# A change to a kernel

A Trainium2 kernel in Tile. Each change is traced through the code before it is run; then its result is given, and at the end why.

## The inputs

From the reference program:

~~~python
D_MODEL = 1024
BATCH = 1
SEQ = 256
DEPTH = 1
DEC_BATCH = 1
DEC_SEQ = 1024
PAST_LEN = 512
GRID_W = 64
MIX_WIDTH = D_MODEL
H_A = 4
DK_A = MIX_WIDTH // 8
DV_A = MIX_WIDTH // 8
H_B = 4
D_HEAD_B = MIX_WIDTH // 16
D_FF = ((8 * D_MODEL // 3 + 127) // 128) * 128
HGRN_CHUNK = 32
Q_BLOCK = 128
ROPE_THETA = 10000.0
N_MOD = 9
EPS = 1e-6
kernel_name = "hymba_hgrn2_diffattn_macaron_dit_step"
_drawn_inputs = setup_inputs
def setup_inputs(seed: int = 0) -> dict:
    key = jax.random.key(seed)
    ks = jax.random.split(key, 24)
    f32 = jnp.float32
    def nrm(k, shape, s=1.0):
        return s * jax.random.normal(k, shape, f32)
    mix_in = 3 * H_A * DK_A + 2 * H_A * DV_A + 3 * H_B * 2 * D_HEAD_B
    mix_out = H_A * DV_A + H_B * 2 * D_HEAD_B
    return {
        "x_prompt": nrm(ks[0], (BATCH, SEQ, D_MODEL)),
        "x_sample": nrm(ks[1], (DEC_BATCH, DEC_SEQ, D_MODEL)),
        "c": nrm(ks[2], (DEC_BATCH, D_MODEL)),
        "cache_attn_k": nrm(ks[3], (DEC_BATCH, DEPTH, PAST_LEN, H_B, 2, D_HEAD_B)),
        "cache_attn_v": nrm(ks[4], (DEC_BATCH, DEPTH, PAST_LEN, H_B, 2 * D_HEAD_B), 0.5),
        "state_hgrn": nrm(ks[5], (DEC_BATCH, DEPTH, 2, H_A, DK_A, DV_A), 0.5),
        "c_ctx": nrm(ks[6], (D_MODEL,)),
        "w_ada": nrm(ks[7], (DEPTH, D_MODEL, N_MOD * D_MODEL), 0.5 * D_MODEL ** -0.5),
        "b_ada": nrm(ks[8], (DEPTH, N_MOD * D_MODEL), 0.02),
        "norm_ffn1": 1.0 + nrm(ks[9], (DEPTH, D_MODEL), 0.05),
        "w_ffn1_in": nrm(ks[10], (DEPTH, D_MODEL, 2 * D_FF), D_MODEL ** -0.5),
        "w_ffn1_out": nrm(ks[11], (DEPTH, D_FF, D_MODEL), D_FF ** -0.5),
        "norm_mix": 1.0 + nrm(ks[12], (DEPTH, D_MODEL), 0.05),
        "w_mix_in": nrm(ks[13], (DEPTH, D_MODEL, mix_in), D_MODEL ** -0.5),
        "w_mix_out": nrm(ks[14], (DEPTH, mix_out, D_MODEL), mix_out ** -0.5),
        "hgrn_lb_logits": nrm(ks[15], (DEPTH + 1, H_A * DK_A), 0.5),
        "hgrn_out_norm": 1.0 + nrm(ks[16], (DEPTH, DV_A), 0.05),
        "attn_q_norm": 1.0 + nrm(ks[17], (DEPTH, D_HEAD_B), 0.05),
        "attn_k_norm": 1.0 + nrm(ks[18], (DEPTH, D_HEAD_B), 0.05),
        "attn_lambda": nrm(ks[19], (DEPTH, 4, D_HEAD_B), 0.1),
        "attn_subln": 1.0 + nrm(ks[20], (DEPTH, 2 * D_HEAD_B), 0.05),
        "norm_ffn2": 1.0 + nrm(ks[21], (DEPTH, D_MODEL), 0.05),
        "w_ffn2_in": nrm(ks[22], (DEPTH, D_MODEL, 2 * D_FF), D_MODEL ** -0.5),
        "w_ffn2_out": nrm(ks[23], (DEPTH, D_FF, D_MODEL), D_FF ** -0.5),
    }
def setup_inputs(seed=0):
    import zlib
    import numpy as np
    out = dict(_drawn_inputs(seed))
    spreads = {}
    factors = {'cache_attn_k': 5.979,
     'cache_attn_v': 4.99,
     'state_hgrn': 8.0,
     'norm_ffn1': 7.363,
     'hgrn_out_norm': 7.363,
     'attn_q_norm': 8.0,
     'attn_lambda': 8.0,
     'attn_subln': 5.978,
     'norm_ffn2': 7.132}
    for name, (base, spread) in spreads.items():
        noise = np.random.default_rng([zlib.crc32(name.encode()), seed]).standard_normal(out[name].shape)
        drawn = base * np.exp(spread * noise) if base else spread * noise
        out[name] = __import__('jax').numpy.asarray(drawn.astype(out[name].dtype))
    for name, factor in factors.items():
        out[name] = (out[name] * factor).astype(out[name].dtype)
    return out
~~~

## The kernel

This version passes the check below. Parts that the changes do not touch are left out, as marked.

~~~python
from collections import deque
from contextlib import ExitStack
import numpy as np
import concourse.bass as bass
import concourse.tile as tile
from concourse import mybir
F32 = mybir.dt.float32
F32R = mybir.dt.float32r
U8 = mybir.dt.uint8
AF = mybir.ActivationFunctionType
ALU = mybir.AluOpType
AX = mybir.AxisListType
PSUM = bass.MemoryType.PSUM
DRAM = bass.MemoryType.DRAM
P = 128
D = 1024
KD = D // P
NS, NP, NC = 1024, 256, 512
NT = NS + NP
TT = NT // P
FF = 2816
NF = FF // P
EPS = 1e-6
LAM_INIT = 0.2
CH = [(0, 512), (512, 512), (1024, 256)]
COND = [0, 0, 1]
FGROUPS = [(f, f + 1) for f in range(0, NF, 2)]
def sub(a, off, dims):
    return bass.AP(tensor=a.tensor, offset=a.offset + off,
                   ap=[list(a.ap[0])] + [list(d) for d in dims])
class Engine:
    def __init__(self, tc, eng):
        self.tc, self.eng, self.pinned = tc, eng, False
    def __getattr__(self, name):
        f = getattr(self.eng, name)
        def call(*a, **k):
            r = f(*a, **k)
            if self.pinned and r is not None:
                self.tc.keep_in_program_order(r)
            return r
        return call
class Engines:
    def __init__(self, tc):
        for n in ("tensor", "vector", "scalar", "gpsimd", "sync"):
            setattr(self, n, Engine(tc, getattr(tc.nc, n)))
    def pin(self, *names):
        for n in ("tensor", "vector", "scalar", "gpsimd", "sync"):
            getattr(self, n).pinned = n in names
class Kern:
    def __init__(self, tc, ins, outs):
        self.tc, self.nc, self.i, self.o = tc, Engines(tc), ins, outs
        self.wq, self.wready, self.side = deque(), deque(), []
        self.h, self.hgen = [None] * 3, [None] * 3
    def pool(self, name, space=None, side=None):
        kw = {} if space is None else {"space": space}
        if space != DRAM:
            kw["reuse_waits"] = "tile"
        if side is not None:
            kw["side"] = side
        return self.tc.tile_pool(name=name, bufs=1, **kw)
    def bank(self, name, cols=512, ps=None):
        pool, bufs = ps or self.ps
        t = pool.tile([P, 512], F32, tag="b", bufs=bufs, name=name)
        return t[:, :cols]
    def wload(self):
        nc = self.nc
        src, name = self.wq.popleft()
        shape = list(src.shape)
        raw = self.wp.tile(shape, F32, tag="wr", bufs=2, name=name + "r")
        nc.sync.dma_start(raw, src)
        hi = self.wp.tile(shape, F32R, tag="wh", bufs=4, name=name + "h")
        nc.scalar.copy(hi, raw)
        lo = self.wp.tile(shape, F32R, tag="wl", bufs=4, name=name + "l")
        nc.gpsimd.tensor_tensor(lo, raw, hi.bitcast(F32), op=ALU.subtract)
        self.wready.append((hi, lo))
    def ahead(self, n):
        while len(self.wready) < n and self.wq:
            self.wload()
    def wpop(self):
        self.ahead(1)
        return self.wready.popleft()
    def wcols(self, w, k0, nk, col, m, name):
        self.wq.append((w[0, k0 * P:(k0 + nk) * P, col:col + m].rearrange("(k p) m -> p k m", p=P), name))
    def tick(self):
        for g in list(self.side):
            if next(g, self) is self:
                self.side.remove(g)
    def finish(self, g):
        if g in self.side:
            for _ in g:
                pass
            self.side.remove(g)
    def finish_all(self):
        while self.side:
            self.tick()
    def mm3(self, out, pairs):
        nc = self.nc
        n = len(pairs)
        for j, (sh, sl, mh, ml) in enumerate(pairs):
            nc.tensor.matmul(out, sh, mh, start=j == 0, stop=False)
            nc.tensor.matmul(out, sh, ml, start=False, stop=False)
            nc.tensor.matmul(out, sl, mh, start=False, stop=j == n - 1)
    def setup(self, cp, tp):
        nc, i = self.nc, self.i
        cc = tp.tile([16, P], F32, tag="cc", bufs=1, name="cc")
        nc.scalar.dma_start(cc[0:8, :], i["c"].rearrange("o (r c) -> (o r) c", c=P))
        nc.scalar.dma_start(cc[8:16, :], i["c_ctx"].rearrange("(r c) -> r c", c=P))
        self.ident = cp.tile([P, P], F32, name="ident")
        nc.sync.dma_start(self.ident, i["c_ident"])
        self.ones = cp.tile([P, P], F32, name="ones")
        nc.gpsimd.memset(self.ones, 1.0)
        self.nh = cp.tile([P, 8], F32, name="nh")
        nc.gpsimd.memset(self.nh, -0.5)
        vec = tp.tile([104, P], F32, tag="vec", bufs=1, name="vec")
# ... lines 115 to 118 left out
        cs = tp.tile([16, P], F32, tag="cs", bufs=1, name="cs")
# ... lines 120 to 122 left out
        self.cst = cp.tile([P, KD, 2, 16], F32, name="cst")
# ... lines 124 to 127 left out
        self.vt = cp.tile([P, 104], F32, name="vt")
        nc.vector.tensor_copy(self.vt, pv)
        dl = cp.tile([P, 4], F32, name="dl")
        nc.vector.tensor_tensor(dl, self.vt[:, 96:100], self.vt[:, 100:104], op=ALU.subtract)
        tau = cp.tile([P, 4], F32, name="tau")
        nc.scalar.activation(tau, dl, AF.Tanh, scale=0.5)
        self.c0 = cp.tile([P, 4], F32, name="c0")
        nc.vector.tensor_scalar(self.c0, tau, 0.25, 0.75, op0=ALU.mult, op1=ALU.add)
        self.c1 = cp.tile([P, 4], F32, name="c1")
        nc.vector.tensor_scalar(self.c1, tau, -0.25, 0.25, op0=ALU.mult, op1=ALU.add)
        self.c1n = cp.tile([P, 4], F32, name="c1n")
        nc.vector.tensor_scalar(self.c1n, tau, 0.25, -0.25, op0=ALU.mult, op1=ALU.add)
        self.mt = [cp.tile([P, KD, 2], F32, name=f"mt{j}") for j in range(9)]
        self.sv = {}
        self.cp = cp
    def ada(self, tp, j, bufs):
        nc, i = self.nc, self.i
        ws = []
        def load(k):
            w = tp.tile([P, D], F32, tag="wada", bufs=bufs, name=f"wada{j}_{k}")
            nc.sync.dma_start(w, i["w_ada"][0, k * P:(k + 1) * P, j * D:(j + 1) * D])
            ws.append(w)
# ... lines 150 to 160 left out
        m = tp.tile([P, 256], F32, tag="wada", bufs=bufs, name=f"mada{j}")
# ... lines 162 to 169 left out
        if j in (1, 4, 7):
            s = self.cp.tile([P, KD, 2], F32, name=f"sv{j}")
# ... lines 172 to 176 left out
    def ada_block(self, tp, hp, b):
        nc, i = self.nc, self.i
        if b == 2:
            w = [hp.tile([P, KD, 256], F32, tag=t, name=f"wadb{t}") for t in ("hh2", "hl2")]
        else:
            w = hp.tile([P, 2, KD, 256], F32, tag=("hl1", "hh1")[b % 2], name=f"wadb{b}")
# ... lines 183 to 195 left out
        m = tp.tile([P, P], F32, tag="mada", bufs=2, name=f"madb{b}")
# ... lines 197 to 202 left out
        if b == 0:
            self.sv[0] = self.cp.tile([P, KD, 2], F32, name="sv1")
# ... lines 205 to 207 left out
    def load_x(self, c, rows):
        o, n = CH[c]
        self.rows[c] = rows
        for t, r in enumerate(rows):
            src = self.i["x_sample"][0][o + t * P:o + (t + 1) * P, :] if c < 2 else \
                self.i["x_prompt"][0][t * P:(t + 1) * P, :]
            self.nc.sync.dma_start(r, src)
    def x_sq(self, tp, c):
        ms = self.ms[c] = self.cp.tile([P, 2, 4], F32, name=f"ms{c}")
        for t, r in enumerate(self.rows[c]):
            for h in range(2):
                sq = tp.tile([P, 512], F32, tag="t", bufs=7, name=f"sqin{c}_{t}_{h}")
                self.nc.scalar.activation(sq, r[:, h * 512:(h + 1) * 512], AF.Square, accum_out=ms[:, h, t:t + 1])
    def x_T(self, xp, c):
        nc = self.nc
        n = CH[c][1]
        xt = self.x[c] = xp.tile([P, KD, n], F32, tag=f"x{c}", name=f"x{c}")
        for d in range(KD):
            b = self.bank(f"xt{c}_{d}", n)
            for t, r in enumerate(self.rows[c]):
                nc.tensor.transpose(b[:, t * P:(t + 1) * P], r[:, d * P:(d + 1) * P], self.ident)
            if d % 2 or c == 1:
                nc.vector.tensor_copy(xt[:, d], b)
            else:
                nc.scalar.copy(xt[:, d], b)
    def sumsq(self, tp, c, d):
        nc = self.nc
        n = CH[c][1]
        h = d // 4
        if d % 4 == 0:
            acc = tp.tile([P, n], F32, tag="t", bufs=7, name=f"sacc{c}_{h}")
            nc.scalar.activation(acc, self.x[c][:, d], AF.Square)
            self.acc[c] = [acc] if h == 0 else self.acc[c] + [acc]
        else:
            sq = tp.tile([P, n], F32, tag="t", bufs=7, name=f"sq{c}_{d}")
            nc.scalar.activation(sq, self.x[c][:, d], AF.Square)
            (nc.vector if h else nc.gpsimd).tensor_tensor(self.acc[c][h], self.acc[c][h], sq, op=ALU.add)
    def norm(self, tp, hp, c, which, ms=None, spill=None, step=4, lag=2):
# ... lines 246 to 259 left out
        m = tp.tile([P, 4], F32, tag="nm", bufs=2, name=f"nm{which}_{c}")
        nc.vector.tensor_scalar(m[:, :nt], ms[:, :nt], 1.0 / D, EPS, op0=ALU.mult, op1=ALU.add)
        r = tp.tile([P, 4], F32, tag="nr", bufs=2, name=f"nr{which}_{c}")
        nc.gpsimd.tensor_tensor(r[:, :nt], m[:, :nt], self.nh[:, :nt], op=ALU.pow)
        dg = tp.tile([P, nt, P], F32, tag="t", bufs=7, name=f"ndg{which}_{c}")
# ... lines 265 to 269 left out
        rb = self.bank(f"rb{which}_{c}", n)
        nc.tensor.matmul(rb, self.ones, dg.rearrange("p a b -> p (a b)"), start=True, stop=True)
        hi = hp.tile([P, KD, n], F32R, tag=f"hh{c}", name=f"hh{which}_{c}")
        lo = hp.tile([P, KD, n], F32R, tag=f"hl{c}", name=f"hl{which}_{c}")
        self.h[c] = hi, lo
        if not which:
            yield
        s, sh = self.sv[which], self.mt[3 * which]
        cd = COND[c]
        for d in range(KD):
            t = tp.tile([P, n], F32, tag="t", bufs=7, name=f"nt{which}_{c}_{d}")
            nc.vector.tensor_tensor(t, self.x[c][:, d], rb, op=ALU.mult)
            nc.scalar.activation(t, t, AF.Identity, scale=s[:, d, cd:cd + 1], bias=sh[:, d, cd:cd + 1])
            if d % 2:
                nc.vector.tensor_copy(hi[:, d], t)
                nc.vector.tensor_tensor(lo[:, d], t, hi[:, d].bitcast(F32), op=ALU.subtract)
            else:
                nc.scalar.copy(hi[:, d], t)
                nc.gpsimd.tensor_tensor(lo[:, d], t, hi[:, d].bitcast(F32), op=ALU.subtract)
            if d % step == step - 1 and d < KD - 1:
                yield
        if spill is not None:
            nc.sync.dma_start(spill[c], self.x[c])
    def start_norm(self, c, g):
        self.hgen[c] = g
        self.side.append(g)
    def need(self, c):
        if self.hgen[c] is not None:
            self.finish(self.hgen[c])
            self.hgen[c] = None
        return self.h[c]
    def ffn_units(self, win, wout, name):
        for fs in FGROUPS:
            for f in fs:
                self.wcols(win, 0, KD, f * P, P, f"{name}g{f}")
                self.wcols(win, 0, KD, FF + f * P, P, f"{name}u{f}")
            for f in fs:
                self.wq.append((wout[0, f * P:(f + 1) * P, :], f"{name}o{f}"))
    def ffn(self, tp, gp, g, name, done):
        nc = self.nc
        gt = {}
        def part_in(f, c, wg, wu):
# ... lines 312 to 315 left out
            s = tp.tile([P, n], F32, tag="t", bufs=7, name=f"{name}s{f}_{c}")
# ... lines 317 to 320 left out
            v = tp.tile([P, n], F32, tag="t", bufs=7, name=f"{name}v{f}_{c}")
            nc.vector.tensor_tensor(v, s, pu, op=ALU.mult)
            gh = gp.tile([P, n], F32R, tag=f"gh{f % 2}_{c}", name=f"{name}gh{f}_{c}")
            nc.scalar.copy(gh, v)
            gl = gp.tile([P, n], F32R, tag=f"gl{f % 2}_{c}", name=f"{name}gl{f}_{c}")
# ... lines 326 to 328 left out
        def part_out(fs, c, wo, last):
            n = CH[c][1]
            for d in range(KD):
                po = self.bank(f"{name}po{fs[0]}_{c}_{d}", n)
                ds = slice(d * P, (d + 1) * P)
                self.mm3(po, [(w[0][:, ds], w[1][:, ds], gt[f, c][0], gt[f, c][1]) for f, w in zip(fs, wo)])
                xx = self.x[c][:, d]
                nc.vector.scalar_tensor_tensor(xx, po, g[:, d, COND[c]:COND[c] + 1], xx, op0=ALU.mult, op1=ALU.add)
                if last:
                    done(c, d)
                if d % (2 if last else 4) == 1:
                    self.tick()
        for fs in FGROUPS[:-1]:
# ... lines 342 to 348 left out
            for c in range(3):
                part_out(fs, c, wo, False)
                if c == 0:
                    self.ahead(2)
# ... lines 353 to 361 left out
        wo = [self.wpop() for f in fs]
        part_out(fs, 0, wo, True)
        for c in range(1, 3):
            part_in(fs[1], c, wg, wu)
        self.ahead(2)
        for c in range(1, 3):
            part_out(fs, c, wo, True)
    def scratch(self, dp):
        self.v_d = dp.tile([P, TT, 512], F32, name="v_d")
        self.gs_d = dp.tile([P, TT, 512], F32, name="gs_d")
        self.va_d = dp.tile([P, TT, 512], F32, name="va_d")
        self.q_d = [dp.tile([P, 4, NT], F32, name=f"q_d{j}") for j in range(2)]
        self.k_d = [dp.tile([P, 4, 512 + NT], F32, name=f"k_d{j}") for j in range(2)]
        self.mo_d = [dp.tile([P, KD, NT], F32, name=f"mo_d{j}") for j in range(2)]
    def mix_consts(self, mp):
        nc, i = self.nc, self.i
        mf = self.apj.tile([P, 7, 64], F32, tag="qy", bufs=3, name="mf")
        nc.sync.dma_start(mf, i["c_mask"])
        self.mask0 = mp.tile([P, 64], F32, name="mask0")
        nc.vector.tensor_copy(self.mask0, mf[:, 0])
        self.mask = mp.tile([P, 6, 64], U8, name="mask")
        nc.vector.tensor_copy(self.mask, mf[:, 1:7])
        self.gam = mp.tile([P, P], F32, name="gam")
        nc.sync.dma_start(self.gam, i["hgrn_out_norm"][0].partition_broadcast(P))
        self.qg = mp.tile([P, 64], F32, name="qg")
        nc.sync.dma_start(self.qg, i["attn_q_norm"][0].partition_broadcast(P))
        nc.vector.tensor_scalar(self.qg, self.qg, -0.125, None, op0=ALU.mult)
        self.kg = mp.tile([P, 64], F32, name="kg")
        nc.sync.dma_start(self.kg, i["attn_k_norm"][0].partition_broadcast(P))
    def load_rope(self, mp, isk):
        self.rope = mp.tile([P, 2, 8, 64], F32, tag="rope", bufs=1, name=f"rope{isk}")
        self.nc.sync.dma_start(self.rope, self.i["c_rope"])
        r3 = self.rope.rearrange("p a t e -> p (a t) e")
        self.nc.gpsimd.tensor_tensor(r3, r3, sub(self.kg if isk else self.qg, 0, [(0, 16), (1, 64)]), op=ALU.mult)
    def tok_units(self, col, name):
        for kh in range(2):
            self.wcols(self.i["w_mix_in"], 4 * kh, 4, col, 256, f"{name}w{kh}")
    def proj_tok(self, name, emit):
        w = [self.wpop(), self.wpop()]
        for pr in range(TT // 2):
            for _ in self.proj_pair(w, name, emit, pr):
                self.tick()
            if pr == 0:
                self.ahead(2)
    def proj_pair(self, w, name, emit, pr):
        b = self.bank(f"{name}b{pr}")
        for j in range(2):
            t = 2 * pr + j
            hh, hl = self.need(t // 4)
            sl = slice(t % 4 * P, (t % 4 + 1) * P)
            self.mm3(b[:, j * 256:(j + 1) * 256],
                     [(hh[:, k, sl], hl[:, k, sl], w[k // 4][0][:, k % 4], w[k // 4][1][:, k % 4])
# ... lines 414 to 420 left out
    def proj_T(self, name, emit):
        w = self.wpop()
        for c, (o, n) in enumerate(CH):
            hh, hl = self.need(c)
            b = self.bank(f"{name}b{c}", n)
            self.mm3(b, [(w[0][:, k], w[1][:, k], hh[:, k], hl[:, k]) for k in range(KD)])
            emit(c, o, n, b)
            self.tick()
            if c == 0:
                self.ahead(3)
    def proj_v(self, ap, hp):
        nc = self.nc
        def emit(pr, b):
            st = ap.tile([P, 2, 256], F32, tag="s2", bufs=3, name=f"hv{hp}_{pr}")
            nc.scalar.copy(st.rearrange("p a b -> p (a b)"), b)
            nc.sync.dma_start(self.v_d[:, 2 * pr:2 * pr + 2, hp * 256:(hp + 1) * 256], st)
        self.proj_tok(f"hi{hp}", emit)
    def proj_g(self, ap, hp):
        nc = self.nc
        def emit(pr, b):
            st = ap.tile([P, 2, 256], F32, tag="s2", bufs=3, name=f"hg{hp}_{pr}")
            f = st.rearrange("p a b -> p (a b)")
            nc.scalar.activation(f, b, AF.Silu)
            nc.gpsimd.tensor_tensor(f.rearrange("p (a b) -> p a b", a=4), f.rearrange("p (a b) -> p a b", a=4),
                                    sub(self.gam, 0, [(0, 4), (1, P)]), op=ALU.mult)
            nc.sync.dma_start(self.gs_d[:, 2 * pr:2 * pr + 2, hp * 256:(hp + 1) * 256], st)
        self.proj_tok(f"hg{hp}", emit)
    def proj_av(self, ap, g):
        nc = self.nc
        def emit(pr, b):
            st = ap.tile([P, 2, 256], F32, tag="s2", bufs=3, name=f"av{g}_{pr}")
            nc.scalar.copy(st.rearrange("p a b -> p (a b)"), b)
            nc.sync.dma_start(self.va_d[:, 2 * pr:2 * pr + 2, g * 256:(g + 1) * 256], st)
            if pr == 4:
                nc.sync.dma_start(self.o["new_attn_v"][0, 0].rearrange("(t p) h e -> p t (h e)", p=P)
                                  [:, :, g * 256:(g + 1) * 256], st)
        return f"av{g}", emit
    def qk_T(self, ap, y, dst, g, col, name):
        nc = self.nc
# ... lines 460 to 464 left out
        hi = ap.tile([P, 512], F32R, tag="hl", bufs=4, name=name + "hi")
        nc.scalar.copy(hi, b)
        lo = ap.tile([P, 512], F32R, tag="hl", bufs=4, name=name + "lo")
        nc.vector.tensor_tensor(lo, b, hi.bitcast(F32), op=ALU.subtract)
        for s, d in ((hi, dst[0]), (lo, dst[1])):
            nc.sync.dma_start(d[:, 2 * g:2 * g + 2, col:col + 256], s.bitcast(F32).rearrange("p (a b) -> p a b", a=2))
    def proj_qk(self, ap, g, isk):
# ... lines 472 to 474 left out
        def emit(pr, b):
            n = f"{nm}{g}_{pr}"
            b3 = b.rearrange("p (a b) -> p a b", a=8)
            sq = ap.tile([P, 512], F32, tag="s2", bufs=3, name=n + "sq")
            nc.scalar.activation(sq, b, AF.Square)
            m = ap.tile([P, 8], F32, tag="qm", bufs=2, name=n + "m")
            nc.vector.reduce_sum(m, sq.rearrange("p (a b) -> p a b", a=8), axis=AX.X)
            nc.vector.tensor_scalar(m, m, 1.0 / 64, EPS, op0=ALU.mult, op1=ALU.add)
            r = ap.tile([P, 8], F32, tag="qr", bufs=2, name=n + "r")
            nc.gpsimd.tensor_tensor(r, m, self.nh, op=ALU.pow)
            yield
            y = ap.tile([P, 512], F32, tag="qy", bufs=3, name=n + "y")
# ... lines 487 to 494 left out
            if pr < 4:
                t2 = ap.tile([P, 512], F32, tag="s2", bufs=3, name=n + "t")
# ... lines 497 to 507 left out
            if isk:
                self.qk_T(ap, y, self.k_d, g, 512 + 256 * pr, n)
            else:
                self.qk_T(ap, y, self.q_d, g, 256 * pr, n)
        return f"{nm}{g}", emit
    def cache_k(self, ap):
        nc = self.nc
        src = self.i["cache_attn_k"][0, 0].rearrange("(t p) h m e -> p t (h m e)", p=P)
        for g in range(2):
            for pr in range(2):
                y = ap.tile([P, 512], F32, tag="qy", bufs=3, name=f"ck{g}_{pr}")
                nc.sync.dma_start(y.rearrange("p (a b) -> p a b", a=2),
                                  src[:, 2 * pr:2 * pr + 2, g * 256:(g + 1) * 256])
                yield
                self.qk_T(ap, y, self.k_d, g, 256 * pr, f"ck{g}_{pr}")
    def hgrn_units(self, hd):
        for col, nm in ((hd * P, "wq"), (1024 + hd * P, "wf"), (1536 + hd * P, "wb")):
            self.wcols(self.i["w_mix_in"], 0, KD, col, P, f"h{hd}{nm}")
    def hgrn_q(self, gp, hd):
        q = gp.tile([P, NT], F32, tag="I", bufs=2, name=f"h{hd}q")
        self.proj_T(f"h{hd}wq", lambda c, o, n, b: self.nc.scalar.copy(q[:, o:o + n], b))
        return q
    def hgrn_in(self, ap, gp, hd, q):
        nc = self.nc
        n_ = f"h{hd}"
        A = gp.tile([P, 2, NT], F32, tag="A", name=n_ + "A")
        B = gp.tile([P, 2, NT], F32, tag="B", name=n_ + "B")
        pr = gp.tile([P, 2, NT], F32, tag="P1", name=n_ + "P1")
        def e_f(dr):
            def e(c, o, n, b):
                t = ap.tile([P, n], F32, tag="s2", bufs=3, name=f"{n_}t{dr}_{c}")
                nc.scalar.activation(t, b, AF.Tanh, scale=0.5)
                nc.vector.tensor_scalar(pr[:, dr, o:o + n], t, self.c1[:, hd:hd + 1], self.c0[:, hd:hd + 1],
                                        op0=ALU.mult, op1=ALU.add)
                nc.gpsimd.tensor_scalar(A[:, dr, o:o + n], t, self.c1n[:, hd:hd + 1], self.c1[:, hd:hd + 1],
                                        op0=ALU.mult, op1=ALU.add)
                nc.vector.tensor_tensor(B[:, 1 - dr, o:o + n], q[:, o:o + n], pr[:, dr, o:o + n], op=ALU.mult)
            return e
        self.proj_T(n_ + "wf", e_f(0))
        self.proj_T(n_ + "wb", e_f(1))
        return A, B, q, pr
    def hgrn(self, ap, gp, hd, arrs):
        nc = self.nc
        A, B, q, pr = arrs
        n_ = f"h{hd}"
        groups = [(0, 4), (4, 8), (8, 10)]
        sc = gp.tile([P, TT, P], F32, tag="sc", name=n_ + "sc")
        s64 = gp.tile([P, TT, 64], F32, tag="v", name=n_ + "s64")
        I = gp.tile([P, NT], F32, tag="I", bufs=2, name=n_ + "I0")
# ... lines 557 to 559 left out
        def interleave(s):
            I = gp.tile([P, NT], F32, tag="I", bufs=2, name=f"{n_}I{s}")
            nc.scalar.copy(I.rearrange("p (c r j) -> p c r j", r=2, j=s),
                           sub(A, 0, [(2 * s, NT // (2 * s)), (NT + s, 2), (1, s)]))
            return I
        def pairs(I, lv, move):
            banks = []
            for a, e in ((0, 8), (8, 10)):
                b = self.bank(f"{n_}s{lv}_{a}", (e - a) * 64)
                for t in range(a, e):
                    for h in range(2):
                        nc.tensor.matmul(b[64 * h:64 * h + 64, (t - a) * 64:(t - a + 1) * 64],
                                         I[:, t * P + 64 * h:t * P + 64 * h + 64], move(t * P, h), start=True, stop=True,
                                         tile_position=(0, 64 * h))
                banks.append((a, e, b.rearrange("p (a b) -> p a b", b=64)))
            return banks
        for a, e, b in pairs(I, "d", lambda o, h: q[:, o + 64 * h:o + 64 * h + 64]):
            nc.vector.tensor_tensor(s64[:, a:e], b, sub(self.mask0, 0, [(0, e - a), (1, 64)]), op=ALU.mult)
        I = interleave(1)
        st = ap.tile([P, 2, P], F32, tag="st", bufs=1, name=n_ + "st")
# ... lines 580 to 582 left out
        for lv in range(7):
            nb = NT // s
            C = nb // 2
# ... lines 586 to 591 left out
            if lv < 6:
                I = interleave(2 * s)
# ... lines 594 to 596 left out
            for a, e, b in banks:
                if lv < 6:
                    nc.vector.copy_predicated(s64[:, a:e], self.mask[:, lv].unsqueeze(1).to_broadcast([P, e - a, 64]), b)
                else:
                    for h in range(2):
                        r = slice(64 * h, 64 * h + 64)
                        nc.scalar.copy(sc[r, a:e, 64 - 64 * h:128 - 64 * h], b[r])
            if lv == 6:
                for h in range(2):
                    r = slice(64 * h, 64 * h + 64)
                    nc.scalar.copy(sc[r, :, 64 * h:64 * h + 64], s64[r])
            p2 = gp.tile([P, nb], F32, tag="P2" if lv % 2 == 0 else "P1", name=f"{n_}P{2 * s}")
# ... lines 609 to 613 left out
        v = gp.tile([P, TT, P], F32, tag="v", name=n_ + "v")
        nc.sync.dma_start(v, self.v_d[:, :, hd * P:(hd + 1) * P])
        yield
        S = gp.tile([P, 2, TT, P], F32, tag="P1", name=n_ + "S")
        fin = ap.tile([P, 2, P], F32, tag="fin", bufs=1, name=n_ + "fin")
        def kt_of(dr, a, e):
            b = self.bank(f"{n_}kt{dr}_{a}", (e - a) * P)
            for t in range(a, e):
                nc.tensor.transpose(b[:, (t - a) * P:(t - a + 1) * P], A[:, dr, t * P:(t + 1) * P], self.ident)
            kt = ap.tile([P, 4, P], F32, tag="hl", bufs=4, name=f"{n_}kt{dr}{a}")
            nc.scalar.copy(kt[:, :e - a].rearrange("p a b -> p (a b)"), b)
            return kt
        def chain(dr, a, e, kt):
            u = self.bank(f"{n_}u{dr}_{a}", (e - a) * P)
            ts = list(range(a, e))[::1 if dr == 0 else -1]
            for t in ts:
                nc.tensor.matmul(u[:, (t - a) * P:(t - a + 1) * P], kt[:, t - a], v[:, t], start=True, stop=True)
            for t in ts:
                ut = u[:, (t - a) * P:(t - a + 1) * P]
# ... lines 633 to 638 left out
                else:
                    src = st[:, dr] if (dr, t) in ((0, 0), (1, 7)) else S[:, dr, t]
                    nc.vector.scalar_tensor_tensor(dst, src, pr[:, dr * TT + t:dr * TT + t + 1], ut,
                                                   op0=ALU.mult, op1=ALU.add)
        order = [((0, 0, 4), (1, 4, 8)), ((0, 4, 8), (1, 0, 4)), ((0, 8, 10), (1, 8, 10))]
        kts = [kt_of(*x) for x in order[0]]
        yield
        for j, pair in enumerate(order):
            for x, kt in zip(pair, kts):
                chain(*x, kt)
            if j < 2:
                kts = [kt_of(*x) for x in order[j + 1]]
            yield
        for dr in range(2):
            nc.sync.dma_start(self.o["new_state"][0, 0, dr, hd], fin[:, dr])
        prev = None
        for a, e in groups:
            w = (e - a) * P
            gs = ap.tile([P, 4, P], F32, tag="s2", bufs=3, name=f"{n_}gs{a}")[:, :e - a]
            nc.sync.dma_start(gs, self.gs_d[:, a:e, hd * P:(hd + 1) * P])
            b = self.bank(f"{n_}o{a}", w)
            for t in range(a, e):
                o = b[:, (t - a) * P:(t - a + 1) * P]
                ops = [(sc[:, t], v[:, t])]
                if t != 8:
                    ops.append((B[:, 1, t * P:(t + 1) * P], st[:, 0] if t == 0 else S[:, 0, t]))
                if t != 9:
                    ops.append((B[:, 0, t * P:(t + 1) * P], st[:, 1] if t == 7 else S[:, 1, t]))
                for j, (l, r) in enumerate(ops):
                    nc.tensor.matmul(o, l, r, start=j == 0, stop=j == len(ops) - 1)
            b3 = b.rearrange("p (a b) -> p a b", b=P)
            y = ap.tile([P, 4, P], F32, tag="s2", bufs=3, name=f"{n_}y{a}")[:, :e - a]
            nc.scalar.activation(y, b3, AF.Square)
            m = ap.tile([P, 4], F32, tag="hm", bufs=2, name=f"{n_}m{a}")[:, :e - a]
            nc.vector.reduce_sum(m, y, axis=AX.X)
            nc.vector.tensor_scalar(m, m, 1.0 / P, EPS, op0=ALU.mult, op1=ALU.add)
            r = ap.tile([P, 4], F32, tag="hr", bufs=2, name=f"{n_}r{a}")[:, :e - a]
            nc.gpsimd.tensor_tensor(r, m, self.nh[:, :e - a], op=ALU.pow)
            nc.vector.tensor_tensor(y, b3, sub(r, 0, [(1, e - a), (0, P)]), op=ALU.mult)
            nc.gpsimd.tensor_tensor(y, y, gs, op=ALU.mult)
            yield
            if prev is not None:
                self.mo_T(ap, *prev)
            prev = (y, hd, a, e, f"{n_}mo{a}")
            yield
        yield
        yield
        self.mo_T(ap, *prev)
    def mo_T(self, ap, y, kt, a, e, name, ps=None):
        nc = self.nc
        w = (e - a) * P
        b = self.bank(name, w, ps)
        for t in range(e - a):
            nc.tensor.transpose(b[:, t * P:(t + 1) * P], y[:, t], self.ident)
        hi = ap.tile([P, 512], F32R, tag="hl", bufs=4, name=name + "hi")[:, :w]
        nc.scalar.copy(hi, b)
        lo = ap.tile([P, 512], F32R, tag="hl", bufs=4, name=name + "lo")[:, :w]
        nc.vector.tensor_tensor(lo, b, hi.bitcast(F32), op=ALU.subtract)
        nc.sync.dma_start(self.mo_d[0][:, kt, a * P:e * P], hi.bitcast(F32))
        nc.sync.dma_start(self.mo_d[1][:, kt, a * P:e * P], lo.bitcast(F32))
    def att_consts(self, cp, tp):
        nc, i = self.nc, self.i
        self.sg = cp.tile([P, P], F32, name="sg")
        nc.sync.dma_start(self.sg, i["attn_subln"][0].partition_broadcast(P))
        nc.vector.tensor_scalar(self.sg, self.sg, 1.0 - LAM_INIT, None, op0=ALU.mult)
        l4 = tp.tile([P, 4, 64], F32, tag="l4", name="l4")
        nc.sync.dma_start(l4.rearrange("p a b -> p (a b)"),
                          i["attn_lambda"][0].rearrange("a b -> (a b)").partition_broadcast(P))
        lp = tp.tile([P, 2, 64], F32, tag="lp", name="lp")
        nc.vector.tensor_tensor(lp, l4[:, 0:4:2], l4[:, 1:4:2], op=ALU.mult)
        ls = tp.tile([P, 2], F32, tag="ls", name="ls")
        nc.vector.reduce_sum(ls, lp, axis=AX.X)
        nc.scalar.activation(ls, ls, AF.Exp)
        self.nlam = cp.tile([P, 1], F32, name="nlam")
        nc.vector.tensor_tensor(self.nlam, ls[:, 1:2], ls[:, 0:1], op=ALU.subtract)
        nc.vector.tensor_scalar(self.nlam, self.nlam, -LAM_INIT, None, op0=ALU.add)
    def att_load(self, hp, hd):
        nc = self.nc
        n_ = f"a{hd}"
        NK = 512 + NT
        z = hd % 2
        qq = hp.tile([P, 2, NT], F32R, tag=f"hh{z}", name=f"{n_}q")
        kk = hp.tile([P, 2, NK], F32R, tag=f"hl{z}", name=f"{n_}k")
        kl = hp.tile([P, NK], F32R, tag=("hh2", "hl2")[z], name=f"{n_}kl")
        qs, k1 = [qq[:, 0], qq[:, 1]], [kk[:, 0], kk[:, 1]]
        for m in range(2):
            a = slice(64 * m, 64 * m + 64)
            for r in range(2):
                nc.sync.dma_start(qs[m][64 * r:64 * r + 64].bitcast(F32), self.q_d[(m + r) % 2][a, hd])
                nc.sync.dma_start(k1[m][64 * r:64 * r + 64].bitcast(F32), self.k_d[0][a, hd])
            if m == 0:
                nc.sync.dma_start(kl.bitcast(F32), self.k_d[1][:, hd])
        return qs, k1, kl
    def att_load_v(self, kp, hd):
        nc = self.nc
        v = kp.tile([P, 14, P], F32, tag="av", bufs=2, name=f"a{hd}v")
        nc.sync.dma_start(v[:, 0:4], self.i["cache_attn_v"][0, 0].rearrange("(t p) h e -> p t h e", p=P)[:, :, hd])
        nc.sync.dma_start(v[:, 4:14], self.va_d[:, :, hd * P:(hd + 1) * P])
        return v,
    def attention(self, hp, ap, tp, psS, first, at_last, rest):
        loaded = {0: first}
        pipe, tails = deque(), []
        def step():
            for g in list(tails):
                if next(g, self) is self:
                    tails.remove(g)
        def tail(args):
            g = self.att_tail(tp, *args)
            next(g)
            tails.append(g)
        def acc(hd, a):
            return (tp.tile([P, 4, P], F32, tag="o4", bufs=3, name=f"a{hd}o4{a}"),
                    tp.tile([P, 4], F32, tag="s0", bufs=3, name=f"a{hd}s0{a}"),
                    tp.tile([P, 4], F32, tag="q0", bufs=3, name=f"a{hd}q0{a}"))
        def back():
            blk, t, args = pipe.popleft()
            next(blk)
            if t in (3, 7):
                tail(args)
        small = None
        for hd in range(4):
            for t in range(8):
                if t == 2:
                    if hd < 3:
                        loaded[hd + 1] = self.att_load(hp, hd + 1) + self.att_load_v(ap, hd + 1)
                    else:
                        at_last()
                    small_acc = acc(hd, 8)
                    small = self.att_prompt(ap, psS, hd, loaded[hd], *small_acc)
                if t % 4 == 0:
                    full_acc = acc(hd, t)
                blk = self.att_block(ap, psS, hd, t, loaded[hd], *full_acc)
                old = pipe[0][0] if len(pipe) == 2 else None
                next(blk)
                if old:
                    next(old)
                    next(old)
                elif rest:
                    next(rest.pop(0))
                next(blk)
                next(blk)
                if old:
                    next(old)
                elif rest:
                    next(rest.pop(0))
                next(blk)
                if pipe:
                    next(pipe[-1][0])
                if old:
                    back()
                if small is not None and next(small, self) is self:
                    small = None
                    tail((hd, 8, 10) + small_acc)
                step()
                pipe.append((blk, t, (hd, t // 4 * 4, t + 1) + full_acc))
        next(pipe[-1][0])
        while pipe:
            for _ in range(3):
                next(pipe[0][0])
            back()
        return tails
    def att_sq(self, ap, o, q, name):
        j = ap.tile([P, P], F32, tag="osq", bufs=2, name=name + "osq")
        self.nc.scalar.activation(j, o, AF.Square, accum_out=q)
    def att_prompt(self, ap, psS, hd, loaded, o2, s0, q0):
        nc = self.nc
        qs, k1, kl, v = loaded
        n_ = f"a{hd}p"
        S = psS.tile([P, 1536], F32, tag="S", bufs=2, name=f"{n_}S")
        ks = slice(1536, 1792)
        for m in range(2):
            r = slice(64 * m, 64 * m + 64)
            for j in range(2):
                out = S[:, (2 * m + j) * 256:(2 * m + j + 1) * 256]
                t = slice((8 + j) * P, (9 + j) * P)
                nc.tensor.matmul(out, qs[m][:, t], k1[m][:, ks], start=True, stop=False)
                nc.tensor.matmul(out, qs[m][r, t], kl[r, ks], start=False, stop=True)
        mx = ap.tile([P, 4], F32, tag="pmx", bufs=1, name=f"{n_}mx")
        nc.vector.tensor_reduce(mx, S[:, 0:1024].rearrange("p (a b) -> p a b", a=4), axis=AX.X, op=ALU.min)
        p = ap.tile([P, 4, 256], F32, tag="pp", bufs=1, name=f"{n_}p")
        s1 = ap.tile([P, 2], F32, tag="ps1", bufs=1, name=f"{n_}s1")
        for m in range(2):
            for j in range(2):
                n = 2 * m + j
                nc.scalar.activation(p[:, n], S[:, n * 256:(n + 1) * 256], AF.Exp, bias=mx[:, n:n + 1], scale=-1.0,
                                     accum_out=(s1 if m else s0)[:, j:j + 1])
        yield
        r1 = ap.tile([P, 2], F32, tag="pr1", bufs=1, name=f"{n_}r1")
        nc.vector.reciprocal(r1, s1)
        cf = ap.tile([P, 2], F32, tag="pcf", bufs=1, name=f"{n_}cf")
        nc.vector.scalar_tensor_tensor(cf, s0[:, 0:2], self.nlam, r1, op0=ALU.mult, op1=ALU.mult)
        for j in range(2):
            nc.vector.scalar_tensor_tensor(p[:, j], p[:, 2 + j], cf[:, j:j + 1], p[:, j], op0=ALU.mult, op1=ALU.add)
        yield
        b = self.bank(f"{n_}T", 512, self.psb)
        for n in range(4):
            nc.tensor.transpose(b[:, n * P:(n + 1) * P], p[:, n // 2, n % 2 * P:(n % 2 + 1) * P], self.ident)
        aT = ap.tile([P, 4, P], F32, tag="paT", bufs=1, name=f"{n_}aT")
        nc.scalar.copy(aT.rearrange("p a b -> p (a b)"), b)
        yield
        o = self.bank(f"{n_}o", 2 * P, self.psb)
        for j in range(2):
            for n in range(2):
                nc.tensor.matmul(o[:, j * P:(j + 1) * P], aT[:, 2 * j + n], v[:, 12 + n], start=n == 0, stop=n == 1)
        nc.vector.tensor_copy(o2[:, 0:2].rearrange("p a b -> p (a b)"), o)
        for j in range(2):
            self.att_sq(ap, o2[:, j], q0[:, j:j + 1], f"{n_}{j}")
    def att_tail(self, ap, hd, a, e, o4, s0, q0):
        nc = self.nc
        n_ = f"a{hd}"
        ne = e - a
        o4, s0, q0 = o4[:, :ne], s0[:, :ne], q0[:, :ne]
        y = ap.tile([P, 4, P], F32, tag="ay", bufs=2, name=f"{n_}y{a}")[:, :ne]
        m = ap.tile([P, 4], F32, tag="am", bufs=2, name=f"{n_}m{a}")[:, :ne]
        r0 = ap.tile([P, 4], F32, tag="ar0", bufs=2, name=f"{n_}r0{a}")[:, :ne]
        nc.vector.reciprocal(r0, s0)
        nc.gpsimd.tensor_tensor(m, q0, r0, op=ALU.mult)
        nc.gpsimd.tensor_tensor(m, m, r0, op=ALU.mult)
        nc.gpsimd.tensor_scalar(m, m, 1.0 / P, EPS, op0=ALU.mult, op1=ALU.add)
        r = ap.tile([P, 4], F32, tag="ar", bufs=2, name=f"{n_}r{a}")[:, :ne]
        nc.gpsimd.tensor_tensor(r, m, self.nh[:, :ne], op=ALU.pow)
        nc.gpsimd.tensor_tensor(r, r, r0, op=ALU.mult)
        nc.gpsimd.tensor_tensor(y, o4, sub(r, 0, [(1, ne), (0, P)]), op=ALU.mult)
        nc.gpsimd.tensor_tensor(y, y, sub(self.sg, 0, [(0, ne), (1, P)]), op=ALU.mult)
        yield
        yield
        yield
        self.mo_T(ap, y, 4 + hd, a, e, f"{n_}mo{a}", self.psb)
    def att_block(self, ap, psS, hd, t, loaded, o4, s0, q0):
        nc = self.nc
        qs, k1, kl, v = loaded
        n_ = f"a{hd}_{t}"
        sl = t % 4
        nk, kc = 1536, 512
        nt = nk // P
        ps, ss, Ss = [], [], []
        def scores(m):
            S = psS.tile([P, 1536], F32, tag="S", bufs=2, name=f"{n_}S{m}")
            for c in range(nk // kc):
                out = S[:, c * kc:(c + 1) * kc]
                ks = slice(c * kc, (c + 1) * kc)
                r = slice(64 * m, 64 * m + 64)
                nc.tensor.matmul(out, qs[m][:, t * P:(t + 1) * P], k1[m][:, ks], start=True, stop=False)
                nc.tensor.matmul(out, qs[m][r, t * P:(t + 1) * P], kl[r, ks], start=False, stop=True)
            Ss.append(S)
        def soft(m):
            S = Ss[m]
            mx = ap.tile([P, 1], F32, tag="mx", bufs=4, name=f"{n_}mx{m}")
            nc.vector.tensor_reduce(mx, S[:, :nk], axis=AX.X, op=ALU.min)
            p = ap.tile([P, 1536], F32, tag=f"p{m}", bufs=3 - m, name=f"{n_}p{m}")[:, :nk]
            s = s0[:, sl:sl + 1] if m == 0 else ap.tile([P, 1], F32, tag="s1", bufs=2, name=f"{n_}s1")
            nc.scalar.activation(p, S[:, :nk], AF.Exp, bias=mx, scale=-1.0, accum_out=s)
            ps.append(p)
            ss.append(s)
        scores(0)
        yield
        soft(0)
        yield
        scores(1)
        yield
        soft(1)
        yield
        r1 = ap.tile([P, 1], F32, tag="r1", bufs=2, name=f"{n_}r1")
        nc.vector.reciprocal(r1, ss[1])
        cf = ap.tile([P, 1], F32, tag="cf", bufs=2, name=f"{n_}cf")
        nc.vector.scalar_tensor_tensor(cf, ss[0], self.nlam, r1, op0=ALU.mult, op1=ALU.mult)
        nc.vector.scalar_tensor_tensor(ps[0], ps[1], cf, ps[0], op0=ALU.mult, op1=ALU.add)
        yield
        aT = ap.tile([P, 12, P], F32, tag="aT", bufs=1, name=f"{n_}aT")
        for j in range(0, 12, 4):
            w = min(4, nt - j)
            if w > 0:
                b = self.bank(f"{n_}T{j}", w * P, self.psb)
                for q in range(w):
                    nc.tensor.transpose(b[:, q * P:(q + 1) * P], ps[0][:, (j + q) * P:(j + q + 1) * P], self.ident)
                nc.scalar.copy(aT[:, j:j + w].rearrange("p a b -> p (a b)"), b)
            yield
        o = self.bank(f"{n_}o", P, self.psb)
        for j in range(nt):
            nc.tensor.matmul(o, aT[:, j], v[:, j], start=j == 0, stop=j == nt - 1)
        nc.vector.tensor_copy(o4[:, sl], o)
        self.att_sq(ap, o4[:, sl], q0[:, sl:sl + 1], n_)
        yield
    def load_mo(self, hp, c, a, e):
        nc = self.nc
        o, n = CH[c]
        if c not in self.mo:
            self.mo[c] = [hp.tile([P, KD, n], F32R, tag=f"{tg}{c}", name=f"mo{tg}{c}") for tg in ("hh", "hl")]
        for j in range(2):
            nc.sync.dma_start(self.mo[c][j][:, a:e].bitcast(F32), self.mo_d[j][:, a:e, o:o + n])
    def load_x2(self, xp, c):
        self.x[c] = xp.tile([P, KD, CH[c][1]], F32, tag=f"x{c}", name=f"xr{c}")
        for d in range(0, KD, 4):
            self.nc.sync.dma_start(self.x[c][:, d:d + 4], self.xd[c][:, d:d + 4])
            yield
    def loads(self, hp, xp):
        for c in range(1, 3):
            for k in range(0, KD, 2):
                self.load_mo(hp, c, k, k + 2)
                if k % 4:
                    yield
            yield from self.load_x2(xp, c)
    def mix_out(self, c, ds, done):
        nc = self.nc
        n = CH[c][1]
        mo = self.mo[c]
        for d in ds:
            w = self.wpop()
            b = self.bank(f"mob{c}_{d}", n)
            self.mm3(b, [(w[0][:, k], w[1][:, k], mo[0][:, k], mo[1][:, k]) for k in range(KD)])
            xx = self.x[c][:, d]
            nc.vector.scalar_tensor_tensor(xx, b, self.mt[5][:, d, COND[c]:COND[c] + 1], xx,
                                           op0=ALU.mult, op1=ALU.add)
            done(c, d)
            self.ahead(3)
            self.tick()
    def out_y(self, tp, c, hf):
        nc = self.nc
        o, n = CH[c]
        dst = self.o["y_sample"][0] if c < 2 else self.o["y_prompt"][0]
        o = o if c < 2 else 0
        yield
        for t in range(n // P):
            r = tp.tile([P, 512], F32, tag="t", bufs=7, name=f"yo{c}_{t}_{hf}")
            b = self.bank(f"yb{c}_{t}_{hf}")
            for q in range(4):
                nc.tensor.transpose(b[:, q * P:(q + 1) * P], self.x[c][:, hf * 4 + q, t * P:(t + 1) * P], self.ident)
            if t % 2:
# ... lines 967 to 972 left out
def build(tc, ins, outs):
    K = Kern(tc, ins, outs)
# ... lines 975 to 977 left out
    MIX = [["g0", "k0"], ["v1", "k1"], ["g1", "q0"], ["q1", "a0", "a1"]]
    COL = {"v": 512, "g": 2048, "q": 2560, "k": 3072, "a": 3584}
    K.tok_units(512, "hi0")
    for hd in range(4):
# ... lines 982 to 988 left out
    with ExitStack() as top:
        cp = top.enter_context(K.pool("cp"))
        K.wp = top.enter_context(K.pool("wp"))
        dp = top.enter_context(K.pool("dp", DRAM))
        K.scratch(dp)
        K.xd = [dp.tile([P, KD, n], F32, name=f"xd{c}") for c, (o, n) in enumerate(CH)]
# ... lines 995 to 997 left out
        with K.pool("xx", side="right") as xp, K.pool("t1", side="right") as t1:
            with K.pool("t0", side="right") as t0:
                K.setup(cp, t0)
                blocks = [K.ada_block(t0, hp, b) for b in range(4)]
                K.load_x(0, [t0.tile([P, D], F32, tag="xin", bufs=4, name=f"xin0_{t}") for t in range(4)])
# ... lines 1003 to 1009 left out
                for b in range(4):
# ... lines 1011 to 1014 left out
                    elif b == 1:
                        K.ahead(2)
                        rows = [hp.tile([P, 2, D], F32, tag=t, name="x1" + t) for t in ("hh2", "hl2")]
                        K.load_x(1, [r[:, j] for r in rows for j in range(2)])
                    next(norm, None)
            with K.pool("g", side="right") as gp, K.pool("t2", side="right") as t2:
                K.load_x(2, [t2.tile([P, D], F32, tag="wada", bufs=2, name=f"xin2_{t}") for t in range(2)])
# ... lines 1022 to 1043 left out
                def done1(c, d):
                    K.sumsq(t1, c, d)
                    if d == KD - 1:
                        K.start_norm(c, K.norm(t1, hp, c, 1, spill=K.xd, lag=(1,4,2)[c]))
# ... lines 1048 to 1059 left out
        for hd in range(4):
# ... lines 1061 to 1066 left out
            for w in MIX[hd]:
                g = int(w[1])
                if w == "g0":
                    K.load_rope(mp, True)
                elif w == "g1":
                    K.load_rope(mp, False)
                if w[0] == "v":
                    K.proj_v(ap, g)
                elif w[0] == "g":
                    K.proj_g(ap, g)
                elif w[0] == "k":
                    K.proj_tok(*K.proj_qk(ap, g, True))
                elif w[0] == "q":
                    K.proj_tok(*K.proj_qk(ap, g, False))
                elif w == "a0":
                    avs = [[K.wpop(), K.wpop(), *K.proj_av(ap, g)] for g in range(2)]
                    def av(g, prs):
                        for pr in prs:
                            for _ in K.proj_pair(avs[g][:2], *avs[g][2:], pr):
                                K.tick()
# ... lines 1087 to 1107 left out
            def done2(c, d):
                K.sumsq(t1, c, d)
                if d == KD - 1:
                    K.start_norm(c, K.norm(t1, hp, c, 2, lag=(2, 2, 1)[c]))
# ... lines 1112 to 1124 left out
                    def done3(c, d):
                        if d % 4 == 3:
                            K.side.append(K.out_y(t1, c, d // 4))
                    K.ffn(t1, gp, K.mt[8], "f2", done3)
                    K.finish_all()
def constants():
# ... lines 1131 to 1137 left out
    inv = np.power(np.float32(10000.0), -np.arange(0, 32, 2, dtype=np.float32) / np.float32(32)).astype(np.float32)
    tok = np.arange(NS)
    row = (tok // 64).astype(np.float32)[:, None] * inv
    col = (tok % 64).astype(np.float32)[:, None] * inv
    cos = np.concatenate([np.cos(row)] * 2 + [np.cos(col)] * 2, axis=1)
    sin = np.concatenate([np.sin(row), -np.sin(row), np.sin(col), -np.sin(col)], axis=1)
    rope = np.stack([cos, sin]).astype(np.float32).reshape(2, 8, P, 64).transpose(2, 0, 1, 3)
    return {"c_ident": np.eye(P, dtype=np.float32), "c_mask": mask, "c_rope": np.ascontiguousarray(rope)}
_INS = ["x_prompt", "x_sample", "c", "cache_attn_k", "cache_attn_v", "state_hgrn", "c_ctx", "w_ada", "b_ada",
        "norm_ffn1", "w_ffn1_in", "w_ffn1_out", "norm_mix", "w_mix_in", "w_mix_out", "hgrn_lb_logits",
        "hgrn_out_norm", "attn_q_norm", "attn_k_norm", "attn_lambda", "attn_subln", "norm_ffn2",
        "w_ffn2_in", "w_ffn2_out"]
_OUTS = {"y_prompt": (1, NP, D), "y_sample": (1, NS, D), "new_attn_k": (1, 1, NP, 4, 2, 64),
         "new_attn_v": (1, 1, NP, 4, P), "new_state": (1, 1, 2, 4, P, P)}
def kernel(**inputs):
    import concourse.bacc as bacc
    from concourse.bass_utils import run_bass_kernel_spmd
    nc = bacc.Bacc("TRN2", target_bir_lowering=False, num_devices=1)
    arrays = {k: np.ascontiguousarray(inputs[k]) for k in _INS}
    arrays.update(constants())
    ins = {k: nc.dram_tensor(k, a.shape, mybir.dt.from_np(a.dtype), kind="ExternalInput").ap()
           for k, a in arrays.items()}
    outs = {k: nc.dram_tensor(k, s, F32, kind="ExternalOutput").ap() for k, s in _OUTS.items()}
    with tile.TileContext(nc) as tc:
        build(tc, ins, outs)
    r = run_bass_kernel_spmd(nc, [arrays], core_ids=[0])
    return tuple(r.results[0][k] for k in _OUTS)
~~~

## The check

Each version is built for the chip and then run in the instruction-level simulator with its race detector on. The run must end, and the outputs must be finite and agree with the reference within bounds. A version can fail by a data race, a semaphore race, a deadlock, NaN or inf, wrong values, a read of memory that it has not written, or a refusal by the build. The simulator fills memory that was never written with NaN and refuses most reads of bytes that still belong to an earlier tile. Tile gives a tile its slot at its first write; tiles of one tag take their slots in the order in which the code first writes them, while other ready work may be reordered; a deadlock over slots is found when the kernel is built.

## Change 1, to the kernel above

~~~diff
--- before.py
+++ after.py
@@ -720,15 +720,19 @@
         qq = hp.tile([P, 2, NT], F32R, tag=f"hh{z}", name=f"{n_}q")
         kk = hp.tile([P, 2, NK], F32R, tag=f"hl{z}", name=f"{n_}k")
         kl = hp.tile([P, NK], F32R, tag=("hh2", "hl2")[z], name=f"{n_}kl")
+        qe = self.wp.tile([P, NS], F32R, tag="wl", bufs=4, name=f"{n_}qe")
         qs, k1 = [qq[:, 0], qq[:, 1]], [kk[:, 0], kk[:, 1]]
         for m in range(2):
             a = slice(64 * m, 64 * m + 64)
             for r in range(2):
                 nc.sync.dma_start(qs[m][64 * r:64 * r + 64].bitcast(F32), self.q_d[(m + r) % 2][a, hd])
                 nc.sync.dma_start(k1[m][64 * r:64 * r + 64].bitcast(F32), self.k_d[0][a, hd])
-            if m == 0:
-                nc.sync.dma_start(kl.bitcast(F32), self.k_d[1][:, hd])
-        return qs, k1, kl
+            o = 64 - 64 * m
+            nc.sync.dma_start(kl[a, 1024 * m:1024 * m + 512].bitcast(F32), self.k_d[1][a, hd, 0:512])
+            nc.sync.dma_start(kl[o:o + 64, 512 * m:512 * m + 1024].bitcast(F32), self.k_d[1][a, hd, 512:1536])
+            nc.sync.dma_start(qe[o:o + 64].bitcast(F32), self.q_d[0][a, hd, 0:NS])
+        nc.sync.dma_start(kl[:, 1536:NK].bitcast(F32), self.k_d[1][:, hd, 1536:NK])
+        return qs, k1, kl, qe
     def att_load_v(self, kp, hd):
         nc = self.nc
         v = kp.tile([P, 14, P], F32, tag="av", bufs=2, name=f"a{hd}v")
@@ -802,7 +806,7 @@
         self.nc.scalar.activation(j, o, AF.Square, accum_out=q)
     def att_prompt(self, ap, psS, hd, loaded, o2, s0, q0):
         nc = self.nc
-        qs, k1, kl, v = loaded
+        qs, k1, kl, _, v = loaded
         n_ = f"a{hd}p"
         S = psS.tile([P, 1536], F32, tag="S", bufs=2, name=f"{n_}S")
         ks = slice(1536, 1792)
@@ -866,20 +870,24 @@
         self.mo_T(ap, y, 4 + hd, a, e, f"{n_}mo{a}", self.psb)
     def att_block(self, ap, psS, hd, t, loaded, o4, s0, q0):
         nc = self.nc
-        qs, k1, kl, v = loaded
+        qs, k1, kl, qe, v = loaded
         n_ = f"a{hd}_{t}"
         sl = t % 4
-        nk, kc = 1536, 512
+        nk = 1536
         nt = nk // P
         ps, ss, Ss = [], [], []
         def scores(m):
             S = psS.tile([P, 1536], F32, tag="S", bufs=2, name=f"{n_}S{m}")
-            for c in range(nk // kc):
-                out = S[:, c * kc:(c + 1) * kc]
-                ks = slice(c * kc, (c + 1) * kc)
-                r = slice(64 * m, 64 * m + 64)
-                nc.tensor.matmul(out, qs[m][:, t * P:(t + 1) * P], k1[m][:, ks], start=True, stop=False)
-                nc.tensor.matmul(out, qs[m][r, t * P:(t + 1) * P], kl[r, ks], start=False, stop=True)
+            q = slice(t * P, (t + 1) * P)
+            for c in range(0, nk, 512):
+                nc.tensor.matmul(S[:, c:c + 512], qs[m][:, q], k1[m][:, c:c + 512], start=True, stop=False)
+            a, o = slice(64 * m, 64 * m + 64), slice(64 - 64 * m, 128 - 64 * m)
+            for c in range(0, nk, 512):
+                if c == 0:
+                    lo = qs[m][a, q], kl[a, 1024 * m:1024 * m + 512]
+                else:
+                    lo = qe[o, q], kl[o, 512 * m + c - 512:512 * m + c]
+                nc.tensor.matmul(S[:, c:c + 512], *lo, start=False, stop=True)
             Ss.append(S)
         def soft(m):
             S = Ss[m]
~~~

### Trace

1. The diff, hunk by hunk.
- Hunk 1, `att_load`: adds `qe`, `[P, 1024]` F32R, in pool `wp`, tag `wl`, `bufs=4`. It replaces the single `kl` load with three DMAs per `m` (two into `kl`, one into `qe`) and one tail DMA for columns 1536:1792. It returns four values.
- Hunk 2, `att_prompt`: unpacks five values and ignores `qe`.
- Hunk 3, `att_block.scores`: three `start=True` matmuls come first, one per 512-column piece of `S`. Three `start=False, stop=True` matmuls follow, on 64-partition operands from rows `a` (c=0) or rows `o` (c=512, 1024).

2. Is every byte of `kl` written once?
- m=0: a=0:64, o=64. `kl[0:64, 0:512]` gets lo map 0, keys 0:512. `kl[64:128, 0:1024]` gets lo map 0, keys 512:1536.
- m=1: a=64:128, o=0. `kl[64:128, 1024:1536]` gets lo map 1, keys 0:512. `kl[0:64, 512:1536]` gets lo map 1, keys 512:1536.
- Tail: `kl[:, 1536:1792]` keeps the old layout.

Rows 0:64 are covered by 0:512, 512:1536 and 1536:1792. Rows 64:128 are covered by 0:1024, 1024:1536 and 1536:1792. There is no overlap and no gap, and source and destination widths match (512, 1024, 256).

3. Contents of `qe`. The source is `self.q_d[0][a, hd, 0:NS]`, the hi part, since `qk_T` stores `(hi, dst[0])`. m=0 puts q hi of map 0 in rows 64:128, and m=1 puts q hi of map 1 in rows 0:64. All 128 rows × 1024 columns are written before any read. Blocks read `q = t*128:(t+1)*128` for t=0..7, so the last column is 1023, in bounds.

4. Values. `qs[m]` rows `64r` hold `q_d[(m + r) % 2]`, so for r=m the index is 0 and rows `a` hold hi. The old second matmul computed q hi × k lo over `ks`. The new operands are:
- m=0, c=0: `qs[0][0:64]`, `kl[0:64, 0:512]`, map 0, keys 0:512.
- m=0, c=512: `qe[64:128]`, `kl[64:128, 0:512]`, map 0, keys 512:1024.
- m=0, c=1024: `kl[64:128, 512:1024]`, keys 1024:1536.
- m=1, c=0: `qs[1][64:128]`, `kl[64:128, 1024:1536]`, map 1, keys 0:512.
- m=1, c=512: o=0:64, `kl[0:64, 512:1024]`, map 1, keys 512:1024.
- m=1, c=1024: `kl[0:64, 1024:1536]`, keys 1024:1536.

Each product equals the old one. Both operands start on the same partition (0 or 64), as the Trainium skill, "TensorE: Matmul & The Clock Gate", requires for the row tile position. Both are F32R in SBUF. `att_prompt` reads `kl[r, 1536:1792]`, whose layout the tail DMA preserves.

5. Accumulation with three groups open. `S` is `[P, 1536]` fp32, 6 KiB per partition, three banks, with one 512-column piece per bank. The Trainium skill, "PSUM — Partial Sum Buffer", states that a first matmul clears written-bits only in the bank of its output. The start at c=512 therefore leaves bank 0's bits set, and the later `start=False` matmul at c=0 adds onto the hi partial sum. The same holds for c=512 and c=1024. Matmuls complete in program order by that page, and each closing matmul depends on the opener through the same bytes. The sums are right.

6. Two row tiles into one bank? That page warns that writes from different row tiles to one bank collide. For m=0 the TensorE sequence is: full→bank 0, full→bank 1, full→bank 2, rows 0:64→bank 0, rows 64:128→bank 1, rows 64:128→bank 2. The two different 64-row tiles (c=0 and c=512) write different banks. Within one `S`, each bank receives one full-array write and one 64-row write; a full-array matmul occupies every row group and is not a concurrent row tile of the same tiling mode.

7. Across `S` tiles. `scores(1)` writes the other slot of tag `S` (`bufs=2`), which is a different set of banks. The next `scores(0)` reuses a slot of that tag. Its first write must follow the release of the earlier tile, which depends on `nc.scalar.activation(p, S[:, :nk], AF.Exp, ...)`. That activation follows all six matmuls of the earlier tile, so rows 0:64 and rows 64:128 never meet in a bank unordered. `att_prompt`'s matmuls are untouched and take their slot under the same release rule.

8. Space. `qe` is 1024 × 4 = 4096 bytes per partition. Existing `wl` tiles are `[P, 8, 128]`, `[P, 4, 256]` and `[P, 1024]` F32R, each 4096 bytes. The tag's slot size and `bufs=4` agree with `wload`, so nothing grows.

9. Slots of tag `wl`: can `qe` close a cycle? During attention, `qe` of head hd is live until block (hd, 7)'s `scores(1)`. `qe` of hd+1 is first written at (hd, t=2). That makes two `qe` tiles at once. The remaining slots may be held by prefetched `lo` weights in `wready` whose readers come after attention. The largest printed prefetch is `self.ahead(3)` in `proj_T` and `mix_out`; `proj_tok` uses `ahead(2)`.
- With W prefetched weights held across attention, heads 0 and 1 need W+2 ≤ 4.
- W=3 gives a cycle: `qe1`'s DMA needs `qe0` released. That release needs blocks 2..7 of head 0, whose inputs were loaded earlier.
- Those blocks do not read `qe1`, and Tile may reorder other ready work. The stores of `mo_T` on the sync queue are not needed by those scores. W=3 would then only delay the load, unless engines are pinned to program order.
- W=4 would block `qe0` for good.

Lines that help decide W and the pinning (within `build` lines 975–988 and 1087–1124) are left out and are not guessed at.

10. End of attention. At hd=3, t=2, `at_last()` runs in place of a load; its body is left out. At that point `qe2`'s readers are all issued, so only `qe3` is live, until block (3, 7). A prefetch of three weights there fits the three free slots. A fourth weight would be ordered after `qe3`'s release. That release depends on scores whose operands are already loaded, not on that weight. No cycle appears in the printed lines.

11. The call that builds `first` is left out. The printed pattern `self.att_load(...) + self.att_load_v(...)` gives a 5-tuple that matches both unpackings.

12. Ordering of the new DMAs. They read `q_d[0]` and `k_d[1]`, DRAM pool tiles written by `qk_T` and tracked like the other reads. The rows read, `[a, hd]`, are the same ones the old loads read. Moving data from DRAM rows 0:64 to SBUF partitions 64:128 is a plain copy, F32 on both sides through `bitcast`, so there is no cast on the sync queue. The removed `kl` load carried only its dependences on `k_d[1]` and the slot; the new `kl` loads carry the same ones.

13. Weighing. Coverage, values, accumulation bits, bank use and space all close on printed lines. The riskiest new accesses are the back-to-back matmuls from row tiles 0 and 64. They are closed by `S[:, c:c + 512]`, which puts them in separate banks. The open risk is a slot deadlock on tag `wl` if prefetched weights fill it across attention, and no printed line shows that. The version is expected to pass.

Verdict before the run: it passes the check (chance of passing: 77 in 100).

### Result

The version passed the check.

## Why change 1 passed

A near version failed with a data race:

~~~text
PsumBankConflict: PSUM bank conflict (core 0): PE WRITE(a0_0S0_13689) and the earlier PE WRITE(a0_0S0_13689) both use PSUM bank 3, partitions 0-31, and nothing orders them: the earlier instruction is PE instruction #9451 and engine PE is only synchronized with PE instructions through #9433. PSUM collision: two Tensor Engine matmuls from different row tiles (stationary operands at SBUF partitions 64 and 0, tiling mode 64x128) write the same PSUM bank quadrant (partitions 0-127 and 0-127) without ordering. The PE array runs different row tiles of one tiling mode concurrently; on trn2 this is NRT error 1004 (PSUM_COLLISION) at 4 or more fp32 columns per matmul and silently wrong sums at 1-2 col [cut]
~~~

From that version to this one:

~~~diff
--- before.py
+++ after.py
@@ -728,7 +728,8 @@
                 nc.sync.dma_start(qs[m][64 * r:64 * r + 64].bitcast(F32), self.q_d[(m + r) % 2][a, hd])
                 nc.sync.dma_start(k1[m][64 * r:64 * r + 64].bitcast(F32), self.k_d[0][a, hd])
-                nc.sync.dma_start(kl[64 * r:64 * r + 64, m * 768:(m + 1) * 768].bitcast(F32),
-                                  self.k_d[1][a, hd, r * 768:(r + 1) * 768])
-            nc.sync.dma_start(qe[64 - 64 * m:128 - 64 * m].bitcast(F32), self.q_d[0][a, hd, 0:NS])
+            o = 64 - 64 * m
+            nc.sync.dma_start(kl[a, 1024 * m:1024 * m + 512].bitcast(F32), self.k_d[1][a, hd, 0:512])
+            nc.sync.dma_start(kl[o:o + 64, 512 * m:512 * m + 1024].bitcast(F32), self.k_d[1][a, hd, 512:1536])
+            nc.sync.dma_start(qe[o:o + 64].bitcast(F32), self.q_d[0][a, hd, 0:NS])
         nc.sync.dma_start(kl[:, 1536:NK].bitcast(F32), self.k_d[1][:, hd, 1536:NK])
         return qs, k1, kl, qe
@@ -881,8 +882,11 @@
             for c in range(0, nk, 512):
                 nc.tensor.matmul(S[:, c:c + 512], qs[m][:, q], k1[m][:, c:c + 512], start=True, stop=False)
-            for r, c, n in ((0, 0, 512), (1, 768, 256), (1, 1024, 512), (0, 512, 256)):
-                rs = slice(64 * r, 64 * r + 64)
-                o = m * 768 + c - 768 * r
-                nc.tensor.matmul(S[:, c:c + n], (qs[m] if r == m else qe)[rs, q], kl[rs, o:o + n], start=False, stop=True)
+            a, o = slice(64 * m, 64 * m + 64), slice(64 - 64 * m, 128 - 64 * m)
+            for c in range(0, nk, 512):
+                if c == 0:
+                    lo = qs[m][a, q], kl[a, 1024 * m:1024 * m + 512]
+                else:
+                    lo = qe[o, q], kl[o, 512 * m + c - 512:512 * m + c]
+                nc.tensor.matmul(S[:, c:c + 512], *lo, start=False, stop=True)
             Ss.append(S)
         def soft(m):
~~~

The riskiest place is the closing matmuls in `scores`, which use 64-partition operands from two row tiles, partitions 0 and 64. The Trainium skill, "PSUM — Partial Sum Buffer", states that different row tiles must not access one bank at the same time, and that software must order them. The message states the same rule.

`S` is 1536 fp32 columns, three banks of 512. The line `nc.tensor.matmul(S[:, c:c + 512], *lo, start=False, stop=True)` writes one whole bank per matmul, so each bank of a block's `S` gets exactly one 64-row write: rows `a` at c=0, rows `o` at c=512 and c=1024.

The near version split the keys at 768. Its entries `(1, 768, 256)` and `(0, 512, 256)` put columns 768:1024 from partitions 64:128 and columns 512:768 from partitions 0:64 into the same middle bank. The columns are disjoint, but Tile gives two TensorE writes to one bank queue order only, and that does not keep different row tiles apart. The message reports two writes to `a0_0S0_13689` in bank 3 from partitions 64 and 0; that is this pair, since no other bank of that tile gets both row tiles. The full-array openers into the same banks stand in both versions and are not what the message blames. The present `kl` layout, split at 512, keeps the tile boundary on a bank boundary. A chip run of this version: not run.

The trace in hindsight. Step 6 decided it: c=0 and c=512 come from different row tiles but land in different banks. Its remark on full-array writes cited no page; the message limits the conflict to row tiles "of one tiling mode".

Step 9 has one false line: "W=3 gives a cycle". Three weights plus `qe0` fill the 4 slots, and `qe1` waits on a release needing only head 0's blocks: a delay, as the step then said.

Step 5's sums hold by program order alone: the shared bytes it cites add no wait between two TensorE writes. Steps 9, 10 and 11 rested on left-out lines, and step 9 did not count the four `K.wpop()` results held in `avs`, which fill the 4 `wl` slots until readers called from left-out lines finish. Step 8's `[P, 4, 256]` shape follows from the printed `tok_units` and `wcols`. The pass settles the `wl` slot deadlock and the unpacking of `first` for this build.

To carry over. When accumulating matmuls are moved onto 64-partition operands at different start partitions, list bank and row tile for each matmul. Two different row tiles of one tiling mode must not write the same PSUM bank quadrant unordered, even on disjoint columns, so here the split between them belongs on a 512-column fp32 boundary.
